# A change to a kernel

A Trainium2 kernel in raw Bass. Each change is traced through the code before it is run; then its result is given, and at the end why.

## The inputs

From the reference program:

~~~python
D_MODEL = 2048
BATCH = 1
SEQ = 256
DEPTH = 1
N_META = 16
BLOCK = 128
PAD = BLOCK - N_META
MIX_W = D_MODEL
GROUP_W = MIX_W // 4
SSM_W = GROUP_W
SSM_H = 16
SSM_G = SSM_W // SSM_H
SSM_P = 64
ML_HEADS = 4
ML_DH = GROUP_W // ML_HEADS
ML_CONV = 4
FX_HEADS = 4
FX_DH = GROUP_W // FX_HEADS
POOL_WINDOWS = (2, 4, 8, 16)
POOL_GW = GROUP_W // len(POOL_WINDOWS)
D_FF = 4 * D_MODEL
EPS = 1e-6
NEG = -1e30
IN_SPLIT = (SSM_W, GROUP_W, GROUP_W, GROUP_W, GROUP_W, ML_HEADS, ML_HEADS, GROUP_W, GROUP_W, GROUP_W, FX_HEADS, GROUP_W)
IN_COLS = sum(IN_SPLIT)
F32 = jnp.float32
_first_inputs = first_inputs
_narrow_inputs = first_inputs
DEPTH_2 = 2
MLA_HEADS = 8
MLA_NOPE_DIM = 128
MLA_ROPE_DIM = 64
MLA_V_DIM = 128
Q_LORA_RANK = 512
KV_LORA_RANK = 256
MLA_WIDTH = MLA_HEADS * MLA_V_DIM
RET_HEADS = 8
RET_QK_DIM = 128
RET_V_DIM = 128
RET_WIDTH = RET_HEADS * RET_V_DIM
RET_CHUNK = 128
MIX_WIDTH = MLA_WIDTH + RET_WIDTH
D_FF_2 = 4 * D_MODEL
Q_BLOCK = 128
def setup_inputs(seed=0):
    out = dict(first_inputs(seed))
    for name, value in second_inputs(seed + 1).items():
        if name != "x":
            out[name + "_2"] = value
    return out
def setup_inputs(seed=0):
    import zlib
    import numpy as np
    out = dict(_drawn_inputs(seed))
    spreads = {}
    factors = {'attn_norm_2': 8.0,
     'q_norm_2': 8.0,
     'kv_norm_2': 8.0,
     'w_uq_2': 4.157,
     'beta_attn_2': 64.0,
     'beta_ret_2': 8.0,
     'mlp_norm_2': 8.0,
     'final_norm_2': 7.726}
    for name, (base, spread) in spreads.items():
        noise = np.random.default_rng([zlib.crc32(name.encode()), seed]).standard_normal(out[name].shape)
        drawn = base * np.exp(spread * noise) if base else spread * noise
        out[name] = __import__('jax').numpy.asarray(drawn.astype(out[name].dtype))
    for name, factor in factors.items():
        out[name] = (out[name] * factor).astype(out[name].dtype)
    return out
~~~

## The kernel

This version passes the check below. Parts that the changes do not touch are left out, as marked.

~~~python
import math
from contextlib import ExitStack
import numpy as np
import concourse.bass as bass
from concourse import mybir
F32 = mybir.dt.float32
F32R = mybir.dt.float32r
I32 = mybir.dt.int32
ALU = mybir.AluOpType
ACT = mybir.ActivationFunctionType
AX = mybir.AxisListType
P = 128
D = 2048
KD = D // P
CHUNKS = D // 512
SEQ = 256
RT = SEQ // P
META = 16
L = META + SEQ
FF = 4 * D
EPS = 1e-6
# ... lines 22 to 28 left out
DH = 128
TAPS = 4
SSM_G, SSM_H, SSM_P = 32, 16, 64
ST = SSM_G * SSM_P // P
# ... lines 33 to 37 left out
W_IN2 = 4928
C_Q, C_KV, C_KR, C_RQ, C_RK, C_RV, C_RG = 0, 512, 768, 832, 1856, 2880, 3904
HEADS2 = 8
DN, DR = 128, 64
# ... lines 42 to 45 left out
V_PRE_MIX, V_PRE_FFN, V_LAM_RE, V_LAM_IM, V_LOG_DT, V_D, V_GLU_B, V_CONV, V_ML_G, V_POOL = (
    0, 16, 32, 48, 64, 80, 84, 92, 124, 128)
V_LAYER, V_PER_LAYER = 132, 54
V_ATTN, V_QN, V_KVN, V_BETA, V_MLP = 0, 16, 20, 22, 38
# ... lines 50 to 53 left out
def constants():
# ... lines 55 to 63 left out
    parts = dict(
        ident=np.eye(P),
        eps=np.full((P, 1), EPS),
# ... lines 67 to 73 left out
    at, place = 0, {}
# ... lines 75 to 78 left out
NORM = dict(ss=1, rsr=1, tr=8, trhi=8, xt=8)
STAGES = dict(
    first_norm=dict(ss=1, rsr=1, xn=2, tr=KD, trhi=KD, xt=KD), w_in1=dict(quad=10, tile=18, evA=36),
    w_out=dict(quad=5, half=1), post=dict(sq=RT, ssum=RT, ss=RT, mo0=CHUNKS, resid0=CHUNKS, resid=CHUNKS),
    pre_ffn=NORM, up=dict(quad=16, tile=48, uph=64, upd=64), down=dict(quad=16, sth=64, stl=64, half=1),
    col=dict(col=1), pre_attn=NORM, w_in2a=dict(quad=4, evA=4, evD=4, half=1),
# ... lines 85 to 92 stand in the diff
             5: (COL_MQ, T_MQ), 6: (COL_MQ + 512, T_MK), 7: (COL_PU, T_PU), 8: (COL_MQ + 1024, T_MV),
             9: (COL_MQ + 1536, T_MO)}
LAST = 9
def tiles_before(q):
    return 0 if q == 0 else 4 * (q - 1)
MIX_PANELS = [("mix", 0), ("glu", 0), ("glu", 1), ("mix", 1), ("glu", 2), ("glu", 3)] + [("mix", i) for i in range(2, 16)]
MIX_ORDER = (4, 5, 6, 7, 0, 1, 2, 3)
def mix_bank(r, n):
    return 4 * (n // 2) + 2 * r + n % 2
# ... lines 102 to 107 stand in the diff
class Steps:
    def __init__(self):
        self.n = {k: 0 for stage in STAGES.values() for k in stage}
        self.per_layer = {k: sum(STAGES[s].get(k, 0) for s in LAYER) for k in self.n}
        self.layer = None
    def stage(self, name):
        at = {}
        for k, steps in STAGES[name].items():
            n = self.n[k]
            at[k] = n if self.layer is None else self.layer * self.per_layer[k] + n
            self.n[k] = n + steps
        return at
    def peek(self, name):
        n = dict(self.n)
        at = self.stage(name)
        self.n = n
        return at
# ... lines 125 to 131 left out
def build(nc, A, out, place, n_const):
    with ExitStack() as ctx:
# ... lines 134 to 136 left out
        whi = sb("whi", [P, 2, 2048], F32R)
        wlo = sb("wlo", [P, 2, 2048], F32R)
        xT_at = -(-nc.sbuf_base // 32) * 32
        xT1 = sb("xT", [P, KD, 2, L], F32R)
        xT = xT1[:, :, :, :].rearrange("p k s t -> p (k s t)")[:, 0:KD * 2 * SEQ].rearrange(
            "p (k n) -> p k n", k=KD)
        under = nc.alloc_sbuf_tensor_at("under_xT", [P, KD * 2 * L], F32, offset=xT_at)
        stage_at = -(-nc.sbuf_base // 32) * 32
        stage = sb("stage", [P, 4, 2 * SEQ], F32R)
# ... lines 146 to 148 left out
        small = sb("small", [P, 2048])
        cst = sb("cst", [P, n_const])
        cols = sb("cols", [P, V_ALL])
        lcol = sb("lcol", [P, V_PER_LAYER])
        ss = sb("ss", [P, 24])
        ss_parts = ss[:, 16:24]
        rs = sb("rs", [P, 16])
        R_ATTN, R_Q, R_KV, R_MLA, R_FFN, R_POST = 0, 2, 4, 6, 8, 10
        ps = ctx.enter_context(nc.psum_tensor("ps", [P, 8, 512], F32))
        def const(name, rows=P):
            at, n = place[name]
            return cst[0:rows, at:at + n]
        ident = const("ident")
        eps = const("eps")
        select = const("select", HEADS1).rearrange("p (h n) -> p h n", h=HEADS1)
        def carve(mem, at, *shape):
            n = int(np.prod(shape))
            v = mem[:, at:at + n]
            if len(shape) == 2:
                return v.rearrange("p (a b) -> p a b", a=shape[0])
            if len(shape) == 3:
                return v.rearrange("p (a b c) -> p a b c", a=shape[0], b=shape[1])
            return v
        hT = carve(big, 0, FF // P, SEQ)
        pT = carve(big, 0, 36, L)
        WORK = 36 * L
# ... lines 175 to 179 left out
        zb = carve(big, WORK + 1024, 2, ST, 32)
# ... lines 181 to 203 left out
        FINE, COARSE = 16, L // 16
# ... lines 205 to 214 left out
        proj = carve(big, 0, RT, W_IN2)
        qn = carve(big, RT * W_IN2, RT, HEADS2, DN + DR)
        HW = RT * W_IN2 + RT * 1536
        qkT = carve(big, HW, 2, 512)
        soft = carve(big, HW + 1024, 2, 384)
        prob = carve(big, HW + 1792, 2, 384)
        probT = carve(big, HW + 2560, 2, 384)
        kv = carve(under, 4608, RT, HEADS2, 256)
        qrT = carve(small, 0, 2, SEQ)
        krT = carve(small, 512, SEQ)
# ... lines 225 to 230 stand in the diff
        pos_f = sb("pos_f", [P, RT])
        tq1, tq2 = carve(small, 1408, 8, 32), carve(small, 1664, 8, 32)
        up_lo = sb("up_lo", [P, 2, SEQ])
# ... lines 234 to 236 left out
        names = ["raw0", "raw1", "raw2", "raw3", "rawg0", "rawg1", "rawg2", "rawg3",
                 "ar", "bct", "bt", "bu", "bur", "col", "cols", "cpy", "ct", "cv1", "cv2", "dS", "em", "evA",
                 "evD", "evT", "fe", "fin", "fl", "fmix", "fn", "fp", "fsc", "ft", "fv", "fx", "g1", "g2",
                 "g3", "g4", "g5", "gel", "gn", "gsh", "gst", "hi", "hn", "ld_cst", "ld_dt", "dtr", "ld_gain", "ld_gb",
# ... lines 241 to 248 stand in the diff
            return ps[0:rows, bank, at:at + n]
        @block.sync
        def _(sp):
            st = Steps()
            def quad(Q, src, view, first=False):
                for u in range(4):
                    if not first:
                        sp.wait_ge(sig["lo"], 4 * Q + u - 3)
                    sp.dma_start(view(raw[:, u, :]), src(u)).then_inc(sig[f"raw{u}"], 16)
            def plain(width):
                return lambda slot: slot[:, 0:width]
            def tiled(k, width):
                return lambda slot: slot[:, 0:k * width].rearrange("p (k n) -> p k n", k=k)
# ... lines 262 to 265 left out
            def square(w, rows0, c0):
                return w[rows0:rows0 + 512, c0].rearrange("(k p) n -> p k n", p=P)
# ... lines 268 to 337 left out
            with sp.Fori(0, DEPTH2) as layer:
# ... lines 339 to 349 left out
                quad(st.stage("w_uq")["quad"], lambda u: w[u * P:u * P + P, :], plain(1536))
                w = of("w_ukv_2")
                quad(st.stage("w_ukv")["quad"], lambda u: w[(u % 2) * P:(u % 2) * P + P,
# ... lines 353 to 361 stand in the diff
                    st.stage(name)
                st.leave()
            for i in range(2 * RT):
                r, c = i // 2, slice(i % 2 * (D // 2), i % 2 * (D // 2) + D // 2)
                sp.wait_ge(sig["fin"], i + 1)
                sp.dma_start(out[0, r * P:(r + 1) * P, c], mo[:, r, c]).then_inc(sig["st_out"], 16)
            sp.wait_ge(sig["st_out"], 16 * 2 * RT)
        @block.tensor
        def _(pe):
            st = Steps()
            mm, tr = pe.matmul, pe.transpose
            def panel_rows(s, chunks, x_of, start, stop, at=0, bank_of=lambda r, n: 4 * r + n, free=None, half=False):
                for r in range(RT):
                    for part, w in ((0, whi), (0, wlo), (1, whi)):
                        for n, (c0, width) in enumerate(chunks):
                            bank = bank_of(r, n)
# ... lines 378 to 384 left out
            def xT_of(k):
                return lambda part, r: xT[:, k, part * SEQ + r * P:part * SEQ + (r + 1) * P]
            def need_panel(Q, u):
                pe.wait_ge(sig["lo"], 4 * Q + u + 1)
            def rows(name, ready=None, free=None, first=0, x_of=xT_of):
                at = st.stage(name)
                chunks = [(n * 512, 512) for n in range(4)]
                for k in range(KD):
                    need_panel(at["quad"], k)
                    if ready:
                        ready(k)
                    panel_rows(k % 2, chunks, x_of((first + k) % KD), k == 0, k == KD - 1, free=free if k == 0 else None,
                               half="half" in at and k == KD - 1).then_inc(sig["pan"], 1)
            def tile_banks(at, tile, ready):
                for b in range(KD // 2):
                    ready(b)
                    for j in range(2):
                        for r in range(RT):
                            last = tr(psum(b, P, at=SEQ * j + P * r), tile(2 * b + j, r), ident)
                    last.then_inc(sig["tr"], 1)
            def norm(name, resid):
                at = st.stage(name)
                tile_banks(at, lambda k, r: x[:, r, k * P:(k + 1) * P],
                           lambda b: pe.wait_ge(sig["resid"], resid["resid"] + b // 2 + 1))
                return at
            def tiles_left(at):
                return lambda r, n: pe.wait_ge(sig["xt"], at["xt"] + 4 * r + n + 1)
# ... lines 412 to 727 left out
            with pe.Fori(0, DEPTH2) as layer:
# ... lines 729 to 764 left out
                for k in range(4):
                    need_panel(at["quad"], k)
                    panel_rows(k % 2, [(0, 512), (512, 512), (1024, 512)],
                               lambda part, r: stage[:, k, part * SEQ + r * P:part * SEQ + (r + 1) * P],
                               k == 0, k == 3, bank_of=lambda r, n: Q_BANKS[r][n],
                               free=left_by_c if k == 0 else None, half=k == 3).then_inc(sig["pan"], 1)
                evq, at = at, st.stage("w_ukv")
                pe.wait_ge(sig["xt"], lora["xt"] + 3)
                def left_by_q(half):
                    def wait(r, n):
                        bank = 4 * r + 2 * half + n
# ... lines 776 to 778 left out
                for u in range(4):
                    half, k = divmod(u, 2)
                    need_panel(at["quad"], u)
                    panel_rows(u % 2, [(0, 512), (512, 512)], xT_of(k), k == 0, k == 1,
# ... lines 783 to 789 stand in the diff
                        pe.wait_ge(sig["evA"], evk["evA"] + 2)
                    if i == 8:
                        pe.wait_ge(sig["rope"], rope["rope"] + 2)
                    if i >= 2:
                        pe.wait_ge(sig["evT"], at["evT"] + (i if i >= 8 else i - 1))
# ... lines 795 to 810 left out
                def head_scores(i):
# ... lines 812 to 814 left out
                    if i >= 2:
                        pe.wait_ge(sig["dS"], at["dS"] + i - 1)
                    t = qkT[:, i % 2, :]
                    bank = 2 + i % 2
                    if i < 8:
                        mm(psum(bank, SEQ), t[:, SEQ:SEQ + P], t[:, 0:SEQ], start=True, stop=True)
                        last = mm(psum(bank, P, at=SEQ), t[:, SEQ + P:2 * SEQ], t[:, P:SEQ], start=True, stop=True)
                    else:
# ... lines 823 to 841 stand in the diff
                        v = [proj[:, r, C_RV + h * P:C_RV + (h + 1) * P] for r in range(RT)]
                    else:
# ... lines 844 to 856 stand in the diff
                    if 1 <= step < 17:
                        head_scores(step - 1)
                    if 2 <= step < 10:
                        head_values(step - 2)
                    if 11 <= step < 19:
# ... lines 862 to 877 stand in the diff
        @block.scalar
        def _(act):
            st = Steps()
            fn = act.activation
            def split(Q, u, width, used=True):
                act.wait_ge(sig[f"raw{u}"], 16 * (Q + 1))
                if used:
                    act.wait_ge(sig["pan"], 4 * Q + u - 1)
                act.copy(whi[:, u % 2, 0:width], raw[:, u, 0:width]).then_inc(sig["hi"], 1)
            def quad(Q, width, then={}, begun=0):
                for u in range(4):
                    if u >= begun:
                        split(Q, u, width)
                    if u + 1 in then:
                        then[u + 1]()
# ... lines 893 to 902 left out
            def norm_hi(at, gains, first=0, banks=range(KD // 2)):
                for b in banks:
                    act.wait_ge(sig["tr"], at["tr"] + b + 1)
                    for j in range(2):
                        k = (first + 2 * b + j) % KD
                        last = fn(xT[:, k, 0:SEQ], psum(b, SEQ, at=SEQ * j), ACT.Copy, scale=gains[:, k:k + 1])
                    last.then_inc(sig["trhi"], 1)
            def norm(name, gains, at_big, col):
                at = st.stage(name)
                def square(r):
                    fn(big[:, at_big + r * D:at_big + (r + 1) * D], x[:, r, :], ACT.Square,
                       accum_out=ss[:, col + r:col + r + 1])
                def scales():
                    square(1)
                    act.drain()
                    fn(rs[:, col:col + RT], ss[:, col:col + RT], ACT.Sqrt, scale=1.0 / D, bias=eps).then_inc(sig["ss"], 1)
                return at, square, {1: lambda: norm_hi(at, gains, banks=FIRST_BANKS),
                            2: lambda: (norm_hi(at, gains, banks=LAST_BANKS), square(0)), 3: scales}
# ... lines 921 to 924 left out
                Q, t0, u0 = at["quad"], at["tile"], at["upd"]
# ... lines 926 to 940 left out
            def down(last_tiles):
                at = st.stage("down")
                def four(i, between=None):
                    for u in range(4):
                        split(at["quad"] + i, u, D)
                        act.copy(stage[:, u, 0:SEQ], hT[:, bass.ds(i * 4 + u, 1), :].rearrange("p o n -> p (o n)"))\
                            .then_inc(sig["sth"], 1)
                        if u == 0 and between:
                            between()
                four(0, last_tiles)
                with act.Fori(1, STAGES["down"]["quad"]) as i:
                    four(i)
                return at
# ... lines 954 to 1181 left out
            with act.Fori(0, DEPTH2) as layer:
# ... lines 1183 to 1267 left out
                def decays(i):
                    if i >= 2:
                        act.wait_ge(sig["dS"], at["dS"] + i - 1)
                    fn(decay[:, i % 2, :], const("rel"), ACT.Exp, scale=LOG_GAMMA[i]).then_inc(sig["wr"], 1)
                def softmax(i):
                    m = i - 8
                    act.wait_ge(sig["nb"], at["nb"] + m + 1)
                    if m >= 2:
                        act.wait_ge(sig["xp"], at["xp"] + m - 1)
                    for r, (c0, c1) in enumerate(((0, P), (P, 384))):
# ... lines 1278 to 1324 stand in the diff
            fn(big[:, 4096:6144], x[:, 0, :], ACT.Square, accum_out=ss[:, 0:1])
            act.wait_ge(sig["resid"], st.n["resid"])
            fn(big[:, 6144:8192], x[:, 1, :], ACT.Square, accum_out=ss[:, 1:2])
            act.drain()
            fn(rs[:, 0:RT], ss[:, 0:RT], ACT.Sqrt, scale=1.0 / D, bias=eps).then_inc(sig["ss"], 1)
        @block.vector
        def _(dve):
            st = Steps()
            tt, ts, stt, copy = dve.tensor_tensor, dve.tensor_scalar, dve.scalar_tensor_tensor, dve.tensor_copy
            MUL, ADD, SUB = ALU.mult, ALU.add, ALU.subtract
            def split(Q, u, width):
                dve.wait_ge(sig["hi"], 4 * Q + u + 1)
                tt(wlo[:, u % 2, 0:width], raw[:, u, 0:width], whi[:, u % 2, 0:width].bitcast(F32), SUB).then_inc(sig["lo"], 1)
            def quad(Q, width, then={}, begun=0):
                for u in range(4):
                    if u >= begun:
                        split(Q, u, width)
                    if u + 1 in then:
                        then[u + 1]()
# ... lines 1344 to 1353 left out
            def norm_lo(at, gains, first=0, banks=range(KD // 2)):
                for b in banks:
                    dve.wait_ge(sig["trhi"], at["trhi"] + b + 1)
                    for j in range(2):
                        k = (first + 2 * b + j) % KD
                        last = stt(xT[:, k, SEQ:2 * SEQ], psum(b, SEQ, at=SEQ * j), gains[:, k:k + 1],
                                   xT[:, k, 0:SEQ].bitcast(F32), MUL, SUB)
                    last.then_inc(sig["xt"], 1)
# ... lines 1362 to 1414 left out
            def add_to_x(name, at, pan, scale=None):
                st.stage(name)
                for r in range(RT):
                    complete(r, at, pan)
                    for n in range(CHUNKS):
                        c = slice(n * 512, (n + 1) * 512)
                        if scale:
                            last = stt(x[:, r, c], psum(4 * r + n), scale(r), x[:, r, c], MUL, ADD)
                        else:
                            last = tt(x[:, r, c], x[:, r, c], psum(4 * r + n), ADD)
                        if r:
                            last.then_inc(sig["resid"], 1)
# ... lines 1427 to 1801 left out
            with dve.Fori(0, DEPTH2) as layer:
# ... lines 1803 to 1846 left out
                def q_rows():
                    dve.wait_ge(sig["pan"], 4 * q["quad"] + 4)
                    flat = qn[:, 1, :, :].rearrange("p h n -> p (h n)")
                    for bank in Q_LEAVE[1]:
                        n = Q_BANKS[1].index(bank)
                        ts(flat[:, n * 512:(n + 1) * 512], psum(bank), rs[:, R_Q + 1:R_Q + 2], None, MUL).then_inc(sig["evD"], 1)
                k = st.stage("w_ukv")
                quad(k["quad"], 1024, {1: q_rows})
                for half in range(2):
                    dve.wait_ge(sig["pan"], 4 * k["quad"] + 2 * half + 2)
                    for n in range(2):
                        ts(kv[:, 1, 4 * half + 2 * n:4 * half + 2 * n + 2, :].rearrange("p h n -> p (h n)"),
# ... lines 1859 to 1865 stand in the diff
                    bank = 2 + i % 2
                    s_ = soft[:, i % 2, :]
                    if i >= 2:
                        if i < 10:
                            dve.wait_ge(sig["vv"], at["vv"] + i - 1)
                        else:
                            dve.wait_ge(sig["pr"], at["pr"] + m - 1)
# ... lines 1873 to 1876 left out
                    else:
# ... lines 1878 to 1882 left out
                        ts(hl[:, m, 0:RT], hl[:, m, 6:6 + RT], -MLA_SCALE, None, MUL).then_inc(sig["nb"], 1)
                def weights(i):
                    m = i - 8
                    dve.wait_ge(sig["xp"], at["xp"] + m + 1)
                    if m >= 2:
# ... lines 1888 to 1916 stand in the diff
            dve.wait_ge(sig["ss"], st.n["ss"] + 1)
            dve.reciprocal(rs[:, 0:RT], rs[:, 0:RT])
            dve.wait_ge(sig["ld_gain"], 48)
            dve.drain()
            for r in range(RT):
                for c in (slice(0, D // 2), slice(D // 2, D)):
                    stt(mo[:, r, c], x[:, r, c], rs[:, r:r + 1], gain[:, c], MUL, MUL).then_inc(sig["fin"], 1)
        @block.gpsimd
        def _(pool):
            st = Steps()
            tt, ts = pool.tensor_tensor, pool.tensor_scalar
            MUL, ADD, SUB = ALU.mult, ALU.add, ALU.subtract
            with nc.allow_non_contiguous_dma(reason="vectors and small blocks"):
                first = P + 1
                pool.dma_start(cst[:, 0:first], A["constants"][:, 0:first]).then_inc(sig["ld_cst"], 16)
                for c, part in enumerate(("re", "im")):
                    b = A[f"ssm_b_{part}"].rearrange("o g p h -> (o g p) h").rearrange("(j q) h -> q j h", q=P)
                    pool.dma_start(load_b[:, c, :, :], b).then_inc(sig["ld_ssm"], 16)
                    cc = A[f"ssm_c_{part}"].rearrange("o g h p -> (o g h) p").rearrange("(a q) p -> q a p", q=P)
# ... lines 1936 to 2024 left out
                def add_first(at):
                    for n in range(CHUNKS):
                        pool.wait_ge(sig["mo0"], at["mo0"] + n + 1)
                        c = slice(n * 512, (n + 1) * 512)
                        tt(x[:, 0, c], x[:, 0, c], mo[:, 0, c], ADD).then_inc(sig["resid0"], 1)
# ... lines 2030 to 2033 left out
                add_first(at)
                pool.wait_ge(sig["resid"], CHUNKS)
# ... lines 2036 to 2041 stand in the diff
                    tt(t2, x2, sin, MUL)
                    pool.drain()
# ... lines 2044 to 2051 left out
                with pool.Fori(0, DEPTH2) as layer:
# ... lines 2053 to 2055 left out
                    first_panels("w_in2a")
                    b = st.stage("w_in2b")
                    for name in ("w_in2c", "lora_norm"):
# ... lines 2059 to 2065 stand in the diff
                    for r in range(RT):
                        rotate(proj[:, r, C_RQ:C_RV].rearrange("p (h n) -> p h n", h=16), 64,
                               wide(rcos, r, 16, 32, 64), wide(rsin, r, 16, 32, 64), t1, t2)
                        last = rotate(proj[:, r, C_KR:C_RQ].rearrange("p (h n) -> p h n", h=1), 32,
                                      wide(rcos, r, 1, 0, 32), wide(rsin, r, 1, 0, 32), t1[:, 0:1, 0:32], t2[:, 0:1, 0:32])
                    last.then_inc(sig["rope"], 1)
                    pool.wait_ge(sig["evA"], q["evA"] + 3)
                    pool.wait_ge(sig["evD"], q["evD"] + 3)
# ... lines 2074 to 2113 stand in the diff
                    for name in ("down", "add_ffn"):
                        st.stage(name)
                    st.leave()
                pool.wait_ge(sig["resid"], CHUNKS * (2 + 2 * DEPTH2 - 1))
# ... lines 2118 to 2122 left out
    for part in (PI_A, PI_B, PI_C):
# ... lines 2124 to 2145 left out
~~~

## The check

Each version is built for the chip and then run in the instruction-level simulator with its race detector on. The run must end, and the outputs must be finite and agree with the reference within bounds. A version can fail by a data race, a semaphore race, a deadlock, NaN or inf, wrong values, a read of memory that it has not written, or a refusal by the build. The simulator fills memory that was never written with NaN and refuses most reads of bytes that still belong to an earlier tile.

## Change 1, to the kernel above

~~~diff
--- before.py
+++ after.py
@@ -85,8 +85,9 @@
     w_in2b=dict(quad=4, evA=4, evD=4, half=1), w_in2c=dict(quad=2, evA=2, evD=2, half=1),
     lora_norm=dict(ss=1, rsr=1, tr=3, trhi=3, xt=3), w_uq=dict(quad=1, evA=3, evD=3, half=1),
     w_ukv=dict(quad=1, evA=4, evD=4), rope=dict(rope=2),
-    heads=dict(tT=16, evT=16, sc=16, wr=8, dS=16, nb=8, pr=8, xp=8, pt=8, vv=16, oo=16),
-    mixed=dict(gn=1, gsq=1, grc=1, ret=1, msum=1, mx=1, mla=1, tr=8, trhi=8, xt=8), w_o=dict(quad=4, half=1),
+    heads=dict(tT=16, evT=16, sc=16, wr=8, dS=16, nb=8, pr=8, xp=8, pt=8, vv=16, oo=8, om=8,
+               gn=1, gsq=1, grc=1, ret=4, rtr=4, rhi=4, rlo=4),
+    mixed=dict(mx=1, mla=1, tr=4, trhi=4, xt=4), w_o=dict(quad=4),
     add_o=dict(resid=CHUNKS), add_ffn=dict(resid=CHUNKS))
 U_STAGE, GATE_STAGE = 0, 1
 PROJECTED = {0: (COL_U, T_U), 2: (COL_FQ, T_FQ), 3: (COL_FQ + 512, T_FK), 4: (COL_FQ + 1024, T_FV),
@@ -102,6 +103,12 @@
 LAYER = ("col", "pre_attn", "w_in2a", "w_in2b", "w_in2c", "lora_norm", "w_uq", "w_ukv", "rope",
          "heads", "mixed", "w_o", "add_o", "pre_ffn", "up", "down", "add_ffn")
 FIRST_BANKS, LAST_BANKS = range(0, 4), range(4, 8)
+W_O_PANELS = [(0, "ret", 0), (0, "ret", 1), (1, "ret", 0), (1, "ret", 1),
+              (0, "mla", 0), (0, "mla", 1), (1, "mla", 0), (1, "mla", 1)]
+W_O_PANELS += [(c, kind, half) for c in (2, 3) for kind in ("mla", "ret") for half in (0, 1)]
+W_O_TILE = dict(ret=0, mla=HEADS2)
+def values_bank(i):
+    return 6 if i == 14 else 7
 LATENT_BANKS = (2, 3, 7)
 Q_BANKS = ((2, 3, 0), (6, 4, 5))
 Q_LEAVE = ((0, 2, 3), (4, 5, 6))
@@ -225,6 +232,8 @@
         decay = carve(small, 768, 2, SEQ)
         hl = sb("hl", [P, 8, 8])
         gstat = carve(small, 1344, 4, 16)
+        moments = carve(small, 1920, 16, 2)
+        stats6 = carve(small, 1952, RT, 6)
         rope_cs = sb("rope_cs", [P, 4 * 96])
         rcos, rsin = [carve(rope_cs, RT * 96 * i, RT, 96) for i in range(2)]
         top_row = carve(rope_cs, 0, L)
@@ -241,8 +250,8 @@
                  "ld_pos", "ld_pw", "ld_rows", "ld_ssm", "ld_x", "ld_xm", "ld_xr", "lo", "mix", "mlx", "msc", "g3f", "fxs", "fxl", "pxs", "pxl", "sxs", "sxl", "mxs", "mxl",
                  "msq", "mst", "mtr", "mx", "nb", "nh", "nv", "oo", "pan", "pl", "pm", "pr", "prm_a", "prm_b",
                  "pt", "pw", "resid", "rope", "rot", "rota", "sc", "sg", "sm", "ss", "st_out", "sth", "stl",
-                 "tT", "tr", "trhi", "upd", "uph", "vev", "vtr", "vv", "wm", "wr", "xn", "xp",
-                 "xt", "gsq", "grc", "ret", "msum", "mla", "half", "rsr", "tile", "sq", "ssum", "yps", "yst", "yt", "prm_c", "s5rot", "yev", "ld_x1", "ld_cst2", "evG", "ld_rows2", "zeros", "cpy2", "rawh0", "rawh1", "rawh2", "rawh3", "xmn", "mo0", "resid0", "zb", "zs"]
+                 "tT", "tr", "trhi", "upd", "uph", "vev", "vtr", "vv", "om", "rtr", "rhi", "rlo", "wm", "wr", "xn", "xp",
+                 "xt", "gsq", "grc", "ret", "mla", "half", "rsr", "tile", "sq", "ssum", "yps", "yst", "yt", "prm_c", "s5rot", "yev", "ld_x1", "ld_cst2", "evG", "ld_rows2", "zeros", "cpy2", "rawh0", "rawh1", "rawh2", "rawh3", "xmn", "mo0", "resid0", "zb", "zs"]
         sig = {n: ctx.enter_context(nc.semaphore(n)) for n in names}
         block = ctx.enter_context(nc.Block())
         def psum(bank, n=512, rows=P, at=0):
@@ -353,9 +362,12 @@
                                                      (u // 2) * 1024:(u // 2) * 1024 + 1024], plain(1024))
                 w = of("w_o_2")
                 Q = st.stage("w_o")["quad"]
-                for part, rows0 in ((0, HEADS2 * P), (1, 0)):
-                    with sp.Fori(0, 2) as i:
-                        quad(Q + 2 * part + i, lambda u: w[bass.ds(i * 512 + rows0 + u * P, P), :], plain(D))
+                with sp.Fori(0, 2) as i:
+                    quad(Q + i, lambda u: w[bass.ds(HEADS2 * P - i * HEADS2 * P + u % 2 * 512, 512),
+                                            u // 2 * 512:u // 2 * 512 + 512].rearrange("(k p) n -> p k n", p=P), tiled(4, 512))
+                with sp.Fori(0, 2) as i:
+                    quad(Q + 2 + i, lambda u: square(w, u * 512, bass.ds(1024 + i * 512, 512)),
+                         tiled(4, 512))
                 mlp(of("w_up_2"), of("w_down_2"))
                 for name in ("col", "pre_attn", "lora_norm", "rope", "heads", "mixed", "add_o", "pre_ffn",
                              "add_ffn"):
@@ -783,7 +795,7 @@
                                bank_of=lambda r, n: 4 * r + 2 * half + n,
                                free=left_by_q(half) if k == 0 else None).then_inc(sig["pan"], 1)
                 evk, rope = at, st.stage("rope")
-                at = st.stage("heads")
+                heads = at = st.stage("heads")
                 def head_transposes(i):
                     if i == 0:
                         pe.wait_ge(sig["rope"], rope["rope"] + 1)
@@ -823,19 +835,19 @@
                         for r, c0 in ((0, 0), (1, P)):
                             keys = (r + 1) * P
                             mm(psum(bank, keys, at=c0), t[:, r * P:(r + 1) * P], t[:, SEQ:SEQ + keys], start=True, stop=False)
-                            last = mm(psum(bank, keys, at=c0), qrT[0:DR, i % 2, r * P:(r + 1) * P], krT[0:DR, 0:keys],
+                            last = mm(psum(bank, keys, at=c0), qrT[:, i % 2, r * P:(r + 1) * P], krT[:, 0:keys],
                                       start=False, stop=True)
                     last.then_inc(sig["sc"], 1)
                 def prob_transposes(i):
                     m = i - 8
                     pe.wait_ge(sig["pr"], at["pr"] + m + 1)
-                    if m >= 2:
-                        pe.wait_ge(sig["pt"], at["pt"] + m - 1)
+                    if m:
+                        pe.wait_ge(sig["pt"], at["pt"] + m)
                     for b in range(3):
-                        last = tr(psum(4 + i % 2, P, at=b * P), prob[:, i % 2, b * P:(b + 1) * P], ident)
+                        last = tr(psum(4, P, at=b * P), prob[:, i % 2, b * P:(b + 1) * P], ident)
                     last.then_inc(sig["xp"], 1)
                 def head_values(i):
-                    h = i % 8
+                    h, bank = i % 8, values_bank(i)
                     if i < 8:
                         pe.wait_ge(sig["dS"], at["dS"] + i + 1)
                         p = soft[:, i % 2, :]
@@ -844,13 +856,45 @@
                         pe.wait_ge(sig["pt"], at["pt"] + i - 8 + 1)
                         p = probT[:, i % 2, :]
                         v = [kv[:, r, h, DN:2 * DN] for r in range(RT)]
-                    if i:
+                    if i == 0:
+                        pe.wait_ge(sig["evD"], evk["evD"] + 4)
+                    elif i <= 8:
                         pe.wait_ge(sig["oo"], at["oo"] + i)
                     else:
-                        pe.wait_ge(sig["evD"], evk["evD"] + 4)
-                    mm(psum(7, P), p[:, 0:P], v[0], start=True, stop=True)
-                    mm(psum(7, P, at=P), p[:, P:SEQ], v[0], start=True, stop=False)
-                    mm(psum(7, P, at=P), p[:, SEQ:384], v[1], start=False, stop=True).then_inc(sig["vv"], 1)
+                        pe.wait_ge(sig["om"], at["om"] + min(i - 8, 6))
+                    mm(psum(bank, P), p[:, 0:P], v[0], start=True, stop=True)
+                    mm(psum(bank, P, at=P), p[:, P:SEQ], v[0], start=True, stop=False)
+                    mm(psum(bank, P, at=P), p[:, SEQ:384], v[1], start=False, stop=True).then_inc(sig["vv"], 1)
+                def retention_transposes(p):
+                    pe.wait_ge(sig["ret"], at["ret"] + p + 1)
+                    if p:
+                        pe.wait_ge(sig["rlo"], at["rlo"] + p)
+                    for j in range(2):
+                        c = C_RQ + (2 * p + j) * P
+                        for r in range(RT):
+                            last = tr(psum(5, P, at=SEQ * j + P * r), proj[:, r, c:c + P], ident)
+                    last.then_inc(sig["rtr"], 1)
+                mixed, w_o = st.peek("mixed"), st.peek("w_o")
+                def w_o_panel(n, kks=range(4)):
+                    c, kind, half = W_O_PANELS[n]
+                    first, last_of = kind == ("ret" if c < 2 else "mla"), kind == ("mla" if c < 2 else "ret")
+                    if kks[0] == 0:
+                        need_panel(w_o["quad"], n)
+                        if n < 2:
+                            pe.wait_ge(sig["rlo"], heads["rlo"] + 2 * n + 2)
+                        if n == 2:
+                            pe.wait_ge(sig["dS"], heads["dS"] + 16)
+                        if kind == "mla":
+                            pe.wait_ge(sig["xt"], mixed["xt"] + 2 * half + 2)
+                    for r in range(RT):
+                        for kk in kks:
+                            k = W_O_TILE[kind] + 4 * half + kk
+                            for part, w in ((0, whi), (0, wlo), (1, whi)):
+                                last = mm(psum(2 * c + r), xT_of(k)(part, r), w[:, n % 2, kk * 512:kk * 512 + 512],
+                                          start=first and half == kk == part == 0 and w is whi,
+                                          stop=last_of and half == 1 and kk == 3 and part == 1)
+                    if kks[-1] == 3:
+                        last.then_inc(sig["pan"], 1)
                 for step in range(16 + 4):
                     if step < 16:
                         head_transposes(step)
@@ -862,16 +906,37 @@
                         prob_transposes(step - 3)
                     if 12 <= step:
                         head_values(step - 4)
+                    if 12 <= step < 16:
+                        retention_transposes(step - 12)
+                    if step >= 16:
+                        w_o_panel((step - 16) // 2, range(2) if step % 2 == 0 else range(2, 4))
                 at = st.stage("mixed")
-                def mixer(b):
-                    if b == 0:
-                        pe.wait_ge(sig["ret"], at["ret"] + 1)
-                    if b == 4:
-                        pe.wait_ge(sig["mla"], at["mla"] + 1)
-                tile_banks(at, lambda k, r: qn[:, r, k - 8, 0:DN] if k >= 8 else
-                           proj[:, r, C_RQ + k * P:C_RQ + (k + 1) * P], mixer)
-                rows("w_o", free=tiles_left(at), first=8)
-                at = norm("pre_ffn", st.stage("add_o"))
+                st.stage("w_o")
+                def mla_transposes():
+                    pe.wait_ge(sig["mla"], at["mla"] + 1)
+                    for b in range(4):
+                        for j in range(2):
+                            for r in range(RT):
+                                last = tr(psum(4 + b, P, at=SEQ * j + P * r), qn[:, r, 2 * b + j, 0:DN], ident)
+                        last.then_inc(sig["tr"], 1)
+                w_o_panel(2)
+                mla_transposes()
+                added = st.stage("add_o")["resid"]
+                at = st.stage("pre_ffn")
+                def x_transposes(b):
+                    pe.wait_ge(sig["resid"], added + b // 2 + 1)
+                    for j in range(2):
+                        for r in range(RT):
+                            k = 2 * b + j
+                            last = tr(psum(b, P, at=SEQ * j + P * r), x[:, r, k * P:(k + 1) * P], ident)
+                    last.then_inc(sig["tr"], 1)
+                for n in range(3, len(W_O_PANELS)):
+                    if n == 15:
+                        for b in range(6):
+                            x_transposes(b)
+                    w_o_panel(n)
+                for b in range(6, 8):
+                    x_transposes(b)
                 down(up(at))
                 st.stage("add_ffn")
                 st.leave()
@@ -1278,47 +1343,66 @@
                         last = fn(prob[:, i % 2, c0:c1], soft[:, i % 2, c0:c1], ACT.Exp, scale=MLA_SCALE,
                                   bias=hl[:, m, r:r + 1], accum_out=hl[:, m, 2 + r:3 + r])
                     last.then_inc(sig["pr"], 1)
-                def head_out(i):
-                    h = i % 8
-                    act.wait_ge(sig["vv"], at["vv"] + i + 1)
-                    o = psum(7, SEQ).rearrange("p (r n) -> p r n", r=RT)
-                    if i < 8:
-                        last = act.copy(proj[:, :, C_RQ + h * P:C_RQ + (h + 1) * P], o)
-                    else:
-                        act.wait_ge(sig["pt"], at["pt"] + i - 8 + 1)
-                        for r in range(RT):
-                            fn(proj[:, r, C_RK + h * P:C_RK + (h + 1) * P], o[:, r, :], ACT.Square,
-                               scale=hl[:, h, 4 + r:5 + r], accum_out=gstat[:, 3, 8 * r + h:8 * r + h + 1])
-                            last = fn(qn[:, r, h, 0:DN], o[:, r, :], ACT.Copy, scale=hl[:, h, 4 + r:5 + r])
-                    last.then_inc(sig["oo"], 1)
+                def retention_out(h):
+                    act.wait_ge(sig["vv"], at["vv"] + h + 1)
+                    act.copy(proj[:, :, C_RQ + h * P:C_RQ + (h + 1) * P],
+                             psum(values_bank(h), SEQ).rearrange("p (r n) -> p r n", r=RT)).then_inc(sig["oo"], 1)
+                def retention_hi(p):
+                    act.wait_ge(sig["rtr"], at["rtr"] + p + 1)
+                    for h in (2 * p, 2 * p + 1):
+                        last = fn(xT[:, h, 0:SEQ], psum(5, SEQ, at=SEQ * (h % 2)), ACT.Copy,
+                                  scale=lcol[:, V_BETA + HEADS2 + h:V_BETA + HEADS2 + h + 1])
+                    last.then_inc(sig["rhi"], 1)
                 for step in range(16 + 4):
                     if step < 16:
                         transposed(step)
                     if 1 <= step < 9:
                         decays(step - 1)
                     if 2 <= step < 10:
-                        head_out(step - 2)
+                        retention_out(step - 2)
+                    if step == 5:
+                        split(w_o["quad"], 0, D)
+                    if step == 10:
+                        act.wait_ge(sig["gn"], at["gn"] + 1)
+                        fn(gstat[:, 2, :], moments[:, :, 1], ACT.Sqrt, bias=eps).then_inc(sig["gsq"], 1)
+                    if 13 <= step < 17:
+                        retention_hi(step - 13)
                     if 10 <= step < 18:
                         softmax(step - 2)
-                    if 12 <= step:
-                        head_out(step - 4)
-                    if step == 16:
-                        act.wait_ge(sig["gn"], mixed["gn"] + 1)
-                        fn(gstat[:, 2, :], gstat[:, 1, :], ACT.Sqrt, scale=1.0 / P, bias=eps).then_inc(sig["gsq"], 1)
-                    if step == 18:
-                        split(w_o["quad"], 0, D)
-                mixed, at = st.stage("mixed"), st.stage("w_o")
-                def mixed_hi():
-                    act.wait_ge(sig["msum"], mixed["msum"] + 1)
+                    if step == 14:
+                        split(w_o["quad"], 1, D)
+                heads, mixed, at = at, st.stage("mixed"), st.stage("w_o")
+                def w_o_split(n):
+                    split(at["quad"] + n // 4, n % 4, D)
+                def mla_scales():
+                    act.wait_ge(sig["om"], heads["om"] + HEADS2)
+                    for r in range(RT):
+                        fn(proj[:, r, C_RK:C_RV].rearrange("p (h n) -> p h n", h=HEADS2), qn[:, r, :, 0:DN], ACT.Square,
+                           accum_out=ss[:, R_MLA + r:R_MLA + r + 1])
+                    act.drain()
                     fn(rs[:, R_MLA:R_MLA + RT], ss[:, R_MLA:R_MLA + RT], ACT.Sqrt, scale=1.0 / (HEADS2 * DN), bias=eps)\
                         .then_inc(sig["mx"], 1)
-                    norm_hi(mixed, lcol[:, V_BETA:V_BETA + KD], first=8)
-                quad(at["quad"], D, {1: mixed_hi}, begun=1)
-                with act.Fori(1, 4) as i:
-                    quad(at["quad"] + i, D)
+                def mla_hi():
+                    for b in range(4):
+                        act.wait_ge(sig["tr"], mixed["tr"] + b + 1)
+                        for h in (2 * b, 2 * b + 1):
+                            last = fn(xT[:, HEADS2 + h, 0:SEQ], psum(4 + b, SEQ, at=SEQ * (h % 2)), ACT.Copy,
+                                      scale=lcol[:, V_BETA + h:V_BETA + h + 1])
+                        last.then_inc(sig["trhi"], 1)
+                w_o_split(2)
+                mla_scales()
+                w_o_split(3)
+                w_o_split(4)
+                mla_hi()
+                for n in range(5, len(W_O_PANELS)):
+                    w_o_split(n)
+                w_o_done = 4 * at["quad"] + len(W_O_PANELS)
                 st.stage("add_o")
                 pre, _, then = norm("pre_ffn", lcol[:, V_MLP:V_MLP + KD], 12288, R_FFN)
-                down(up(then))
+                def first_hi():
+                    act.wait_ge(sig["pan"], w_o_done)
+                    norm_hi(pre, lcol[:, V_MLP:V_MLP + KD], banks=FIRST_BANKS)
+                down(up({**then, 1: first_hi}))
                 st.stage("add_ffn")
                 st.leave()
             act.wait_ge(sig["resid"], st.n["resid"] - CHUNKS + 1)
@@ -1859,7 +1943,7 @@
                            psum(4 + 2 * half + n), rs[:, R_KV + 1:R_KV + 2], None, MUL).then_inc(sig["evD"], 1)
                 st.stage("rope")
                 at = st.stage("heads")
-                mixed = st.peek("mixed")
+                w_o = st.peek("w_o")
                 def scores(i):
                     m = i - 8
                     dve.wait_ge(sig["sc"], at["sc"] + i + 1)
@@ -1888,29 +1972,81 @@
                         dve.wait_ge(sig["vv"], at["vv"] + i - 1)
                     dve.reciprocal(hl[:, m, 4:4 + RT], hl[:, m, 2:2 + RT])
                     copy(probT[:, i % 2, :], psum(4 + i % 2, 384)).then_inc(sig["pt"], 1)
-                for step in range(16 + 4):
+                def moments_of(h):
+                    dve.wait_ge(sig["oo"], at["oo"] + h + 1)
+                    for r in range(RT):
+                        dve.bn_stats(stats6[:, r, :], proj[:, r, C_RQ + h * P:C_RQ + (h + 1) * P])
+                    dve.drain()
+                    for r in range(RT):
+                        last = dve.bn_aggr(moments[:, 8 * r + h, :], stats6[:, r, :])
+                    dve.drain()
+                    return last
+                def retention_lo(p):
+                    dve.wait_ge(sig["rhi"], at["rhi"] + p + 1)
+                    for h in (2 * p, 2 * p + 1):
+                        last = stt(xT[:, h, SEQ:2 * SEQ], psum(5, SEQ, at=SEQ * (h % 2)),
+                                   lcol[:, V_BETA + HEADS2 + h:V_BETA + HEADS2 + h + 1], xT[:, h, 0:SEQ].bitcast(F32), MUL, SUB)
+                    last.then_inc(sig["rlo"], 1)
+                def mla_out(i):
+                    h = i % 8
+                    dve.wait_ge(sig["vv"], at["vv"] + i + 1)
+                    o = psum(values_bank(i), SEQ).rearrange("p (r n) -> p r n", r=RT)
+                    for r in range(RT):
+                        last = ts(qn[:, r, h, 0:DN], o[:, r, :], hl[:, h, 4 + r:5 + r], None, MUL)
+                    last.then_inc(sig["om"], 1)
+                for step in range(16 + 5):
+                    if 13 <= step:
+                        mla_out(step - 5)
+                    if step == 10:
+                        moments_of(7).then_inc(sig["gn"], 1)
                     if 1 <= step < 17:
                         scores(step - 1)
+                    if 3 <= step < 10:
+                        moments_of(step - 3)
+                    if step == 6:
+                        split(w_o["quad"], 0, D)
+                    if step == 10:
+                        dve.wait_ge(sig["gsq"], at["gsq"] + 1)
+                        dve.reciprocal(gstat[:, 2, :], gstat[:, 2, :]).then_inc(sig["grc"], 1)
                     if 11 <= step < 19:
                         weights(step - 3)
-                    if step == 17:
-                        dve.wait_ge(sig["gsq"], mixed["gsq"] + 1)
-                        dve.reciprocal(gstat[:, 2, :], gstat[:, 2, :]).then_inc(sig["grc"], 1)
-                mixed, heads, at = st.stage("mixed"), at, st.stage("w_o")
-                split(at["quad"], 0, D)
-                dve.wait_ge(sig["oo"], heads["oo"] + 16)
-                dve.tensor_reduce(ss[:, R_MLA:R_MLA + RT], gstat[:, 3, :].rearrange("p (r h) -> p r h", r=RT), AX.X, ADD)\
-                    .then_inc(sig["msum"], 1)
+                    if 13 <= step < 17:
+                        retention_lo(step - 13)
+                    if step == 15:
+                        split(w_o["quad"], 1, D)
+                    if step == 19:
+                        split(w_o["quad"], 2, D)
+                mixed, at = st.stage("mixed"), st.stage("w_o")
+                def w_o_split(n):
+                    split(at["quad"] + n // 4, n % 4, D)
+                def mla_lo():
+                    for b in range(4):
+                        dve.wait_ge(sig["trhi"], mixed["trhi"] + b + 1)
+                        for h in (2 * b, 2 * b + 1):
+                            last = stt(xT[:, HEADS2 + h, SEQ:2 * SEQ], psum(4 + b, SEQ, at=SEQ * (h % 2)),
+                                       lcol[:, V_BETA + h:V_BETA + h + 1], xT[:, HEADS2 + h, 0:SEQ].bitcast(F32), MUL, SUB)
+                        last.then_inc(sig["xt"], 1)
+                def add_columns(c):
+                    dve.wait_ge(sig["pan"], 4 * at["quad"] + (6, 8, 12, 16)[c])
+                    cc = slice(512 * c, 512 * c + 512)
+                    for r in range(RT):
+                        last = tt(x[:, r, cc], x[:, r, cc], psum(2 * c + r), ADD)
+                    last.then_inc(sig["resid"], 1)
                 dve.wait_ge(sig["mx"], mixed["mx"] + 1)
                 dve.reciprocal(rs[:, R_MLA:R_MLA + RT], rs[:, R_MLA:R_MLA + RT])
                 dve.drain()
                 for r in range(RT):
                     last = ts(qn[:, r, :, 0:DN], qn[:, r, :, 0:DN], rs[:, R_MLA + r:R_MLA + r + 1], None, MUL)
                 last.then_inc(sig["mla"], 1)
-                quad(at["quad"], D, {1: lambda: norm_lo(mixed, lcol[:, V_BETA:V_BETA + KD], first=8)}, begun=1)
-                with dve.Fori(1, 4) as i:
-                    quad(at["quad"] + i, D)
-                add_to_x("add_o", at, 4 * at["quad"] + 16)
+                w_o_split(3)
+                w_o_split(4)
+                mla_lo()
+                for n in range(5, len(W_O_PANELS)):
+                    w_o_split(n)
+                    if n in (7, 9, 13):
+                        add_columns((7, 9, 13).index(n))
+                add_columns(3)
+                st.stage("add_o")
                 at = down(up(norm("pre_ffn", lcol[:, V_MLP:V_MLP + KD], R_FFN, 2, "up")))
                 add_to_x("add_ffn", at, 4 * at["quad"] + 64, ffn_scale)
                 st.leave()
@@ -2036,6 +2172,9 @@
                 gains(A["g_post_ffn"])
                 st.stage("down")
                 add_first(st.stage("post"))
+                pool.wait_ge(sig["resid"], 2 * CHUNKS)
+                pool.memset(small[DR:P, 0:3 * SEQ], 0.0)
+                pool.drain()
                 def rotate(head, half, cos, sin, t1, t2):
                     x1, x2 = head[..., 0:half], head[..., half:2 * half]
                     tt(t1, x1, sin, MUL)
@@ -2059,7 +2198,7 @@
                         st.stage(name)
                     q = st.stage("w_uq")
                     st.stage("w_ukv")
-                    rope, heads, mixed = st.stage("rope"), st.stage("heads"), st.stage("mixed")
+                    rope, heads = st.stage("rope"), st.stage("heads")
                     pool.wait_ge(sig["evA"], b["evA"] + 2)
                     pool.wait_ge(sig["evD"], b["evD"] + 2)
                     t1, t2 = carve(big, HW, 16, 64), carve(big, HW + 1024, 16, 64)
@@ -2074,40 +2213,24 @@
                     for r in range(RT):
                         last = rotate(qn[:, r, :, DN:DN + DR], 32, wide(rcos, r, 8, 0, 32), wide(rsin, r, 8, 0, 32), tq1, tq2)
                     last.then_inc(sig["rope"], 1)
-                    pool.wait_ge(sig["oo"], heads["oo"] + 8)
-                    ret = proj[:, :, C_RQ:C_RK].rearrange("p r (h n) -> p r h n", h=HEADS2)
-                    sq = proj[:, :, C_RV:C_RG].rearrange("p r (h n) -> p r h n", h=HEADS2)
-                    heads8 = lambda i, r: gstat[:, i, 8 * r:8 * r + 8]
-                    over = lambda v: v.unsqueeze(2).to_broadcast([P, HEADS2, P])
-                    def totals(dst):
-                        n = P // 4
-                        while n:
-                            pool.drain()
-                            to = sq[:, :, :, 0:n] if n > 1 else dst
-                            last = tt(to, sq[:, :, :, 0:n], sq[:, :, :, n:2 * n], ADD)
-                            n //= 2
-                        return last
-                    means, variances = (gstat[:, i, :].rearrange("p (r h n) -> p r h n", r=RT, n=1) for i in range(2))
-                    tt(sq[:, :, :, 0:64], ret[:, :, :, 0:64], ret[:, :, :, 64:P], ADD)
-                    totals(means)
+                    pool.wait_ge(sig["grc"], heads["grc"] + 1)
+                    for r in range(RT):
+                        y = proj[:, r, C_RQ:C_RQ + 2 * P].rearrange("p (h n) -> p h n", h=2)
+                        tt(y, y, moments[:, 8 * r:8 * r + 2, 0:1].to_broadcast([P, 2, P]), SUB)
                     pool.drain()
-                    ts(gstat[:, 0, :], gstat[:, 0, :], 1.0 / P, None, MUL)
-                    pool.drain()
-                    for r in range(RT):
-                        tt(ret[:, r, :, :], ret[:, r, :, :], over(heads8(0, r)), SUB)
-                    pool.drain()
-                    for r in range(RT):
-                        tt(sq[:, r, :, :], ret[:, r, :, :], ret[:, r, :, :], MUL)
-                    pool.drain()
-                    tt(sq[:, :, :, 0:64], sq[:, :, :, 0:64], sq[:, :, :, 64:P], ADD)
-                    totals(variances).then_inc(sig["gn"], 1)
-                    for r in range(RT):
-                        tt(proj[:, r, C_RQ:C_RK], proj[:, r, C_RQ:C_RK], proj[:, r, C_RG:W_IN2], MUL)
-                    pool.drain()
-                    pool.wait_ge(sig["grc"], mixed["grc"] + 1)
-                    for r in range(RT):
-                        last = tt(ret[:, r, :, :], ret[:, r, :, :], over(heads8(2, r)), MUL)
-                    last.then_inc(sig["ret"], 1)
+                    for p in range(4):
+                        for h in (2 * p, 2 * p + 1):
+                            for r in range(RT):
+                                y, i = proj[:, r, C_RQ + h * P:C_RQ + (h + 1) * P], 8 * r + h
+                                if p:
+                                    ts(y, y, moments[:, i, 0:1], gstat[:, 2, i:i + 1], SUB, MUL)
+                                else:
+                                    ts(y, y, gstat[:, 2, i:i + 1], None, MUL)
+                        pool.drain()
+                        c = slice(C_RQ + 2 * p * P, C_RQ + 2 * (p + 1) * P)
+                        g = slice(C_RG + 2 * p * P, C_RG + 2 * (p + 1) * P)
+                        tt(proj[:, :, c], proj[:, :, c], proj[:, :, g], MUL).then_inc(sig["ret"], 1)
+                    st.stage("mixed")
                     for name in ("w_o", "add_o", "pre_ffn"):
                         st.stage(name)
                     first_panels("up")
~~~

### Trace

1. Hunks in order.
   - STAGES: `heads` gains `om`, `gn`, `gsq`, `grc`, `ret`, `rtr`, `rhi`, `rlo`, with `oo=8`; `mixed` shrinks; `w_o` loses `half`.
   - Helpers: `W_O_PANELS`, `W_O_TILE`, and `values_bank` (bank 6 for i=14, else 7).
   - Carves: `moments` at small 1920..1951, `stats6` at 1952..1963.
   - Names: `om`, `rtr`, `rhi`, `rlo` in, `msum` out.
   - SP: the w_o panels become 512-row by 512-column blocks.
   - PE: 128-row rope matmul; prob transposes into bank 4 only; new waits in `head_values`; `retention_transposes` into bank 5; `w_o_panel` into banks 0..7; new mla and x transposes.
   - ACT: `retention_out`, `retention_hi`, `mla_scales`, `mla_hi`.
   - DVE: `moments_of`, `retention_lo`, `mla_out`, `mla_lo`, `add_columns`.
   - Pool: one memset of `small[DR:P, 0:3 * SEQ]`, and a retention norm per pair of heads.

2. Stage counts. Do the increments fit? `oo`: `retention_out` for h=0..7 gives 8. `om`: `mla_out(step - 5)` for steps 13..20 gives i=8..15, so 8. `ret`, `rtr`, `rhi` and `rlo` are 4 each. `mixed` `tr`, `trhi` and `xt` are 4 each. `resid` gets one per `add_columns`, 4 in all. They agree. `peek("w_o")` before `mixed` is staged is harmless, because `w_o` holds only `quad` and `mixed` does not.

3. Panels against SP. n=0..3 come from i=0, at rows `1024 + u%2*512` and columns `u//2*512`: (0,ret,0), (0,ret,1), (1,ret,0), (1,ret,1). With i=1 the rows start at 0, giving the mla panels 4..7. `square(w, u * 512, ...)` gives mla 0, mla 1, ret 0, ret 1 for c=2 and c=3, as `W_O_PANELS` lists them. The old `first=8` put retention heads against rows 1024 onward with gain V_BETA+8+h; the new gains match. `start` occurs once per bank, at half=kk=part=0 with `whi`. Whether the loop value supports `1024 - i*1024` is not printed.

4. Rope matmul. Who writes rows 64..127 of `qrT` and `krT`? `qrT` is 0..511 and `krT` 512..767; the memset covers columns 0..767 from partition 64. Whether anything else in the layer writes those rows of `small` lies in left-out lines.

5. Moments. `moments_of(0..6)` run at DVE steps 3..9 and head 7 at step 10, each behind `oo` h+1. ACT waits `gn` at step 10, then DVE waits `gsq` at step 10; DVE has already issued the `gn` increment, and ACT's step-10 work before it needs nothing later from DVE. No cycle. Drains separate `bn_stats`, `bn_aggr` and the next use.

6. Prob transposes. The changed PE line is `last = tr(psum(4, P, at=b * P), prob[:, i % 2, b * P:(b + 1) * P], ident)`, with the wait `pe.wait_ge(sig["pt"], at["pt"] + m)`. The reader is in DVE `weights`, and the diff keeps it as context: `copy(probT[:, i % 2, :], psum(4 + i % 2, 384)).then_inc(sig["pt"], 1)`. Do they name one bank?
   - i=8: written to bank 4, read from bank 4.
   - i=9: written to bank 4, read from bank 5.
   - i=11, 13, 15: likewise written to 4 and read from 5.

   So odd heads copy bank 5, which holds `kv` product leftovers or retention transposes. Those bytes have been written, so this is not an unwritten read.

7. Is the wrong read of bank 5 ordered with the retention transposes? PE step 12 issues `head_scores(11)`, `prob_transposes(9)`, `head_values(8)`, then `retention_transposes(0)`, which writes `psum(5, P, at=SEQ * j + P * r)`.
   - Its own wait is `ret` >= base+1; for p=0 there is no `rlo` wait. `ret` follows `grc`, which DVE raises at step 10, before `weights(9)` at DVE step 12.
   - `head_values(8)` waits `pt` base+1 (i=8 only) and `oo` base+8. `prob_transposes(9)` waits `pt` base+1.
   - The `pt` increment of `weights(9)` is base+2, first awaited by `prob_transposes(10)` at PE step 13, after the write.

   DVE reads bank 5 once `xp` reaches base+2, which PE raises just before those instructions. Nothing orders the DVE read of bank 5 before the PE write of bank 5. The Trainium skill's PSUM page says a TensorE write and a VectorE read in one bank and quadrant at once collide, and the hardware does not arbitrate. Here the bytes overlap as well (columns 0..383 against 0..511).

8. Later odd heads. `retention_transposes(1)` waits `rlo` 1, raised at DVE step 13. `weights(11)` at DVE step 14 waits for an `xp` that PE issues after those transposes, and `retention_transposes(2)` waits `rlo` 2, which follows `weights(11)` in DVE's queue. That PE/DVE pair is ordered. ACT `retention_hi(1)`, however, reads bank 5 at ACT step 14 on `rtr` alone, with nothing ordering it against `weights(11)`: a second same-bank meeting, read against read. The PSUM page counts those as collisions too.

9. Values banks. i=14 uses bank 6 and i=15 bank 7, both behind `om` 6, that is, through i=13; the last bank 7 reader is done. `mla_transposes` waits `mla`, which follows all `om`. Panel 1's `rlo` 4 wait ends the retention chain's use of bank 5, and panel 2's `dS` 16 wait frees banks 2 and 3. These close.

10. Split order. ACT splits panel 0 at step 5, 1 at step 14, 2 after its loop; DVE at steps 6, 15, 19. ACT's split 2 waits `pan` base+1, given at PE step 17, which needs `rlo` 2 from DVE step 14. DVE step 19 therefore ends. Panel 1 at PE steps 18 and 19 needs `rlo` 4 from DVE step 16. No deadlock.

11. Tail. `add_columns` waits 6, 8, 12 and 16 panels, matching the last panel of each column. Before panel 15, x transposes b=0..5 wait `resid` 1..3; DVE adds column 2 right after split 13, before split 14. `first_hi` waits all 16 panels before rewriting `xT`. These close.

12. Weighing. The bank mismatch certainly puts wrong probabilities into odd MLA heads, so the values would be wrong even with no detector. Met earlier, in the first layer at heads step 12, is the unordered pair: the DVE copy of bank 5 for i=9 against PE's `retention_transposes(0)`. With the race detector on, that should be reported before outputs are compared. The forecast is a data race on PSUM bank 5, with wrong values as the alternative.

Verdict before the run: it fails with a data race (chance of passing: 2 in 100).

### Result

The version failed with a data race.

~~~text
PsumBankConflict: PSUM bank conflict (core 0): DVE READ(ps) and the earlier PE WRITE(ps) both use PSUM bank 5, partitions 0-31, and nothing orders them: the earlier instruction is PE instruction #7384 and engine DVE is only synchronized with PE instructions through #7377.
Prior Instruction I-6179 :  PE Matmult out=[dt.float32@ps_set+2944:[[4096, 128], [1, 128]]] in=[dt.float32@cst_set:[[2177, 128], [1, 128]], dt.float32@big_set+5888:[[16384, 128], [1, 128]]] start_tensor_calc=True stop_tensor_calc=True is_transpose=True tile_size=(128, 128) tile_position=(0, 0)  update:S[rtr]++1
Current Instruction I-11251 : DVE TensorCopy out=[dt.float32@big_set+15872:[[16384, 128], [1, 384]]] in=[dt.float32@ps_set+2560:[[4096, 128], [1, 384]]]  update:S[pt]++1
~~~

## Trying a fix

Steps 6 and 7 found it. The PE write at `ps_set+2944` is the last transpose of `retention_transposes(0)`; the DVE read of 384 columns at `ps_set+2560`, bank 5, into `big_set+15872` is the `weights(9)` copy, which should read bank 4.

~~~diff
--- before.py
+++ after.py
@@ -1972,5 +1972,5 @@
                         dve.wait_ge(sig["vv"], at["vv"] + i - 1)
                     dve.reciprocal(hl[:, m, 4:4 + RT], hl[:, m, 2:2 + RT])
-                    copy(probT[:, i % 2, :], psum(4 + i % 2, 384)).then_inc(sig["pt"], 1)
+                    copy(probT[:, i % 2, :], psum(4, 384)).then_inc(sig["pt"], 1)
                 def moments_of(h):
                     dve.wait_ge(sig["oo"], at["oo"] + h + 1)
~~~

Every `weights` copy now reads the bank that `prob_transposes` writes, after `xp`, and the existing `pt` wait keeps the next transposes off bank 4 until the copy is done. Bank 5 is left to the `rtr`, `rhi`, `rlo` chain, which also removes the ACT and DVE meeting of step 8. No count changes and no wait is added, so no deadlock arises. The remaining risk is a later fault, such as other use of the zeroed rows of `small` in left-out lines. Chance of passing: 88 in 100.

The patched version passed the check.

The run confirms that the one-line patch ends the conflict and that outputs agree with the reference; the patched version was not run on a chip. It cures the fault: every `weights` copy now reads the bank its transposes fill. It adds no wait and gives up nothing of the change. The forecast's risk about the zeroed rows of `small` rested on left-out lines; the check raised nothing there.

## Why change 1 failed

What one engine writes to a bank, another engine has to read from that same bank on every trip, and the next writer of a bank and quadrant, on another engine than its last reader, has to be ordered after that reader.

Before the change, `prob_transposes` and `weights` both named `4 + i % 2`, and the `pt` wait of two heads back guarded each bank. No printed line of the heads stage gave bank 5 a second use.

A chip would be harmed. Even without overlap in time, odd heads use the wrong probabilities. The Trainium skill's PSUM page says a TensorE write and a VectorE read of one bank and quadrant at once collide, without arbitration.

The trace in hindsight. Step 6 found the mismatch and step 7 the unordered pair; the message confirms the copy's read of bank 5 and the missing order, and the printed code shows that the probabilities went to bank 4.

Step 8's second meeting, `retention_hi(1)` against `weights(11)`, holds on the printed waits, and the same gap exists between `retention_hi(0)` and `weights(9)`. The message names neither. The patched version has neither, since its copy reads bank 4.

Steps 3 and 4 leaned on things not printed: whether the loop value supports the expression in the row slice, and other writers of `small`. The patched version keeps those parts and passes, so the check raised nothing there. The wrong values forecast in step 12 were never reached.

To carry over. When a change moves a write to another bank or gives a bank a new writer, compare the bank that every producer and every consumer names on every engine, unchanged lines included, on every kind of trip; here, odd and even.
